# A change to a kernel

A Trainium2 kernel in raw Bass. Each change is traced through the code before it is run; then its result is given, and at the end why.

## The inputs

From the reference program:

~~~python
D_MODEL = 1024
BATCH = 1
SEQ = 512
DEPTH = 1
S5_GROUPS = 16
S5_GROUP_DIM = 16
S5_WIDTH = S5_GROUPS * S5_GROUP_DIM
S5_STATE = 64
S5_DT_MIN = 1e-3
S5_DT_MAX = 1e-1
MLSTM_HEADS = 4
MLSTM_HEAD_DIM = 96
MLSTM_WIDTH = MLSTM_HEADS * MLSTM_HEAD_DIM
MLSTM_CHUNK = 128
CONV_WIDTH = 4
FOX_HEADS = 6
FOX_HEAD_DIM = 64
FOX_WIDTH = FOX_HEADS * FOX_HEAD_DIM
FOX_BLOCK = 128
N_BRANCHES = 3
FFN_HIDDEN = -(-8 * D_MODEL // (3 * 256)) * 256
EPS = 1e-6
IN_SIZES = (S5_WIDTH,
            MLSTM_WIDTH,
            MLSTM_WIDTH,
            MLSTM_WIDTH,
            MLSTM_HEADS,
            MLSTM_HEADS,
            FOX_WIDTH,
            FOX_WIDTH,
            FOX_WIDTH,
            FOX_HEADS,
            N_BRANCHES * D_MODEL)
N_IN = S5_WIDTH + 3 * MLSTM_WIDTH + 2 * MLSTM_HEADS + 3 * FOX_WIDTH + FOX_HEADS + N_BRANCHES * D_MODEL
kernel_name = 'hybrid_s5_mlstm_fox_adaln'
~~~

The reference program's inputs, by name, type and shape:

~~~text
x: float32 [1, 512, 1024]
c: float32 [1, 1024]
mod_w: float32 [1, 1024, 6144]
mod_b: float32 [1, 6144]
norm1_g: float32 [1, 1024]
norm2_g: float32 [1, 1024]
w_in: float32 [1, 1024, 5646]
b_in: float32 [1, 5646]
s5_a_re: float32 [1, 16, 64]
s5_a_im: float32 [1, 16, 64]
s5_log_dt: float32 [1, 16]
s5_b_re: float32 [1, 16, 64, 16]
s5_b_im: float32 [1, 16, 64, 16]
s5_c_re: float32 [1, 16, 16, 64]
s5_c_im: float32 [1, 16, 16, 64]
s5_d: float32 [1, 256]
s5_w_glu: float32 [1, 256, 256]
mlstm_conv_w: float32 [1, 4, 384]
mlstm_conv_b: float32 [1, 384]
mlstm_wq: float32 [1, 4, 96, 96]
mlstm_wk: float32 [1, 4, 96, 96]
mlstm_norm_g: float32 [1, 384]
w_up_s5: float32 [1, 256, 1024]
w_up_mlstm: float32 [1, 384, 1024]
w_up_fox: float32 [1, 384, 1024]
w_out: float32 [1, 1024, 1024]
ffn_w1: float32 [1, 1024, 2816]
ffn_w3: float32 [1, 1024, 2816]
ffn_w2: float32 [1, 2816, 1024]
final_g: float32 [1024]
~~~

## The kernel

This version passes the check below. Parts that the changes do not touch are left out, as marked.

~~~python
import math
from contextlib import ExitStack
import concourse.bass as bass
from concourse import mybir
F32 = mybir.dt.float32
F32R = mybir.dt.float32r
I32 = mybir.dt.int32
ALU = mybir.AluOpType
ACT = mybir.ActivationFunctionType
AX = mybir.AxisListType
P = 128
D = 1024
KB = D // P
# ... lines 14 to 19 left out
NS5 = S5W // GD * NST // P
MH, MD = 4, 96
# ... lines 22 to 25 left out
MAGIC = 1.5 * 2.0 ** 23
TWO_PI = 2.0 * math.pi
C1 = 6.28125
C2 = 0.0019352436065673828
C3 = TWO_PI - C1 - C2
# ... lines 31 to 57 left out
def build(nc, x, c, mod_w, mod_b, norm1_g, norm2_g, w_in, b_in, a_re, a_im, log_dt, b_re, b_im,
# ... lines 59 to 61 left out
    with es:
# ... lines 63 to 66 left out
        def sem(name):
            return es.enter_context(nc.semaphore(name))
# ... lines 69 to 76 left out
        ident = sm("ident", [P])
# ... lines 78 to 85 left out
        sp = sm("sp", [26, NS5])
        spi = sm("spi", [NS5], I32)
        th_hi_r = sm("th_hi_r", [NS5], F32R)
# ... lines 89 to 93 left out
        epst = sm("epst", [1])
        halfpi = sm("halfpi", [1])
        warm = sm("warm", [1])
        sel = sm("sel", [10], F32R)
        warm2 = sm("warm2", [1])
# ... lines 99 to 107 left out
        assert small[0] <= 7, small[0]
# ... lines 109 to 117 left out
        tab_c = at("tab_c", [P, NS5, L], F32, 67)
        tab_s = at("tab_s", [P, NS5, L], F32, 83)
# ... lines 120 to 131 left out
        X = 131
# ... lines 133 to 138 left out
        tpos = at("tpos", [P, L], F32, X + 11.5)
        bT = at("bT", [P, 2, NS5, P], F32, X + 13.5)
# ... lines 141 to 146 left out
        Z = X + 29.5
# ... lines 148 to 160 left out
        negm = at("negm", [MH, L], F32, Z + 38.125)
        bsrc = at("bsrc", [P, 2, NS5, GD], F32, Z + 38.125)
        bbar = at("bbar", [P, 2, NS5 * GD], F32, Z + 39.125)
# ... lines 164 to 168 left out
        tmpp = at("tmpp", [P, L], F32, Z + 44.125)
        macc = at("macc", [P, 2, 256], F32, Z + 44.125)
        modrow = at("modrow", [1, 2, 512], F32, Z + 32.125)
        assert Z + 46.125 <= 207.5
# ... lines 173 to 183 left out
        mt = [at("mt0", [P, 3, L], F32, 115), at("mt1", [P, 3, L], F32, X)]
# ... lines 185 to 192 left out
        sil = at("sil", [P, 2, L], F32, 159)
        aa = at("aa", [P, 2, L], F32, 163)
# ... lines 195 to 201 left out
        assert 171 <= XT
        ps = [es.enter_context(nc.psum_tensor(f"bank{i}", [P, 512], F32)) for i in range(8)]
# ... lines 204 to 232 left out
        s_g2mm = sem("gate2_columns")
        s_modc = sem("mod_columns_ready")
        s_ssq = sem("x_square_sums")
        s_std = sem("std_ready")
        s_xn = sem("x_normalised")
        s_xt = sem("x_transposed")
        s_xnc = sem("x_transposed_copied")
        s_hhi = sem("h_hi_ready")
        s_hs = sem("h_in_float32")
        s_hlo = sem("h_lo_ready")
        s_evac = sem("w_in_chunk_out")
# ... lines 244 to 249 stand in the diff
        s_btc = sem("s5_b_copied")
        s_ct = sem("s5_c_transposed")
        s_ctc = sem("s5_c_placed")
        s_bu = sem("s5_bu_done")
        s_buc = sem("s5_bu_copied")
        s_pool = sem("s5_pool_products")
        s_scan = sem("s5_scans")
        s_state = sem("s5_states")
        s_ymm = sem("s5_y_accumulated")
        s_ypre = sem("s5_y_pre")
        s_gelu = sem("s5_gelu")
        s_glu = sem("s5_glu_product")
        s_glut = sem("s5_glu_tanh")
# ... lines 263 to 268 stand in the diff
        s_conv = sem("conv_ready")
        s_convt = sem("conv_tanh")
        s_cx = sem("conv_silu")
        s_vt = sem("v_transposed")
        s_vc = sem("v_copied")
        s_pad = sem("padding_zeroed")
        s_mqk = sem("mlstm_qk_product")
        s_mqkc = sem("mlstm_qk_copied")
        s_ms = sem("mlstm_scores")
        s_md = sem("mlstm_decay_arguments")
        s_me = sem("mlstm_decays")
# ... lines 280 to 302 left out
        s_x2t = sem("x_retransposed")
        s_x2c = sem("x_retransposed_copied")
        s_up = sem("w_up_gated")
        s_sum = sem("merged_sum")
        s_mhi = sem("merged_hi")
        s_mlo = sem("merged_lo")
        s_col = sem("columns_out")
        s_sq = sem("squares_ready")
        s_sqa = sem("squares_accumulated")
        s_sqmm = sem("squares_summed")
        s_dg = sem("rstd_diagonal")
# ... lines 314 to 320 stand in the diff
        s_sil = sem("silu_ready")
        s_ahi = sem("act_hi_ready")
        s_alo = sem("act_lo_ready")
        s_gf = sem("final_gain_loaded")
        s_fin = sem("x2_transposed")
        s_og = sem("out_gain_applied")
        s_oa = sem("out_first_half_ready")
        s_ot = sem("out_second_half_ready")
        s_out = sem("out_stored")
        block = es.enter_context(nc.Block())
        def win_cols(kind, i):
# ... lines 332 to 341 left out
        assert row == P
        SLOT_LOADS = {}
        count = [0, 0, 0, 0]
        for s in range(S_F1):
            count[s % 4] += 16 * (3 if s == 0 or S_UP <= s < S_OUT else 1)
            SLOT_LOADS[s] = count[s % 4]
        for s in range(S_F1, S_F2 + 24):
            SLOT_LOADS[s] = SLOT_LOADS[s - 4] + 16
        assert S_F1 % 4 == 1 and S_F2 % 4 == 1
        (DT, MAG, EM1, ANG, TH, KQ, SN, SH, CM1, PP, QQ, DEN, CR, CI, T1, T2, THP, TLO, POL,
         T3) = range(20)
# ... lines 353 to 358 stand in the diff
        H2_POOL = (2, 5)
        BT_BANK = (2, 3, 6, 1)
        FBANK = (0, 1, 2, 3, 7, 4, 5, 0)
        @block.sync
        def _(sp_):
            sp_.wait_ge(s_zero, 1)
            sp_.dma_start(rows2[96:104, :], row_view(c[0], 8)).then_inc(s_rows, 16)
            sp_.dma_start(rows2[0:8, :], a_re.rearrange("(i g) n -> i (g n)", g=2)).then_inc(s_rows, 16)
            sp_.dma_start(rows2[32:40, :], a_im.rearrange("(i g) n -> i (g n)", g=2)).then_inc(s_rows, 16)
            sp_.dma_start(ldt2[64:72, :], log_dt.rearrange("(i g) -> i g", g=2)).then_inc(s_rows, 16)
            for src, n, r in ROWS1[5:]:
# ... lines 370 to 405 left out
            for e in range(2 * KB):
# ... lines 407 to 420 left out
                for d in range(12):
# ... lines 422 to 425 left out
                    if d >= 3:
                        sp_.wait_ge(s_up, 12 if d < 7 else 3 * KB)
# ... lines 428 to 458 left out
        def _(pool):
            nc.gpsimd.memset(ident[:], 0.0).then_inc(s_const, 1)
# ... lines 461 to 463 left out
            nc.gpsimd.affine_select(out=ident[:], in_=ident[:], compare_op=ALU.not_equal, fill=1.0, base=0,
                                    pattern=[[-1, P]], channel_multiplier=1).then_inc(s_const, 1)
            nc.gpsimd.affine_select(out=negmask[:], in_=negmask[:], compare_op=ALU.is_ge, fill=NEG, base=0,
                                    pattern=[[-1, P]], channel_multiplier=1).then_inc(s_const, 1)
            nc.gpsimd.memset(raw[:, 0], 0.0).then_inc(s_pad, 1)
            nc.gpsimd.iota(tpos[:], pattern=[[1, L]], base=0, channel_multiplier=0,
                           allow_small_or_imprecise_dtypes=True).then_inc(s_const, 1)
            nc.gpsimd.memset(wqk[:], 0.0).then_inc(s_pad, 1)
            T, TS = nc.gpsimd.tensor_tensor, nc.gpsimd.tensor_scalar
            w0 = modA[:, 0]
            pool.wait_ge(s_mod0[0], 16)
            pool.wait_ge(s_cf, 1)
            T(w0, w0, bcast(cf[:], 512), ALU.mult).then_inc(s_modp, 1)
# ... lines 477 to 482 stand in the diff
            for i in range(NS5):
                s_, c_ = tab_s[:, i], tab_c[:, i]
                pool.wait_ge(s_buc, i + 1)
                pool.wait_ge(s_tab, 2 * (i + 1))
                if i:
                    pool.wait_ge(s_state, i)
                nc.gpsimd.tensor_tensor(pb[:, 0], s_, bu[:, 1], ALU.mult).then_inc(s_pool, 1)
                nc.gpsimd.tensor_tensor(pb[:, 1], s_, bu[:, 0], ALU.mult).then_inc(s_pool, 1)
                pool.wait_ge(s_scan, 2 * (i + 1))
                nc.gpsimd.tensor_tensor(pb[:, 0], s_, bu[:, 1], ALU.mult).then_inc(s_pool, 1)
                nc.gpsimd.tensor_tensor(pb[:, 1], s_, bu[:, 0], ALU.mult).then_inc(s_pool, 1)
            for h in range(MH):
                for j in range(NT):
                    pool.wait_ge(s_mp, NT * h + j + 1)
                    dst = pm[:, PJ[j]:PJ[j] + P]
                    nc.gpsimd.affine_select(out=dst, in_=dst, compare_op=ALU.is_ge, fill=0.0, base=0,
                                            pattern=[[1, P]], channel_multiplier=-1).then_inc(s_mk, 1)
            for e in range(2, 18):
                for d in range(12):
                    if MOD_AT[d] == e - 1:
                        pool.wait_ge(s_mprod, d + 1)
# ... lines 504 to 510 stand in the diff
                    pool.wait_ge(s_sum, 2 * n + 1)
                    T(mt[b][:, 0], mt[b][:, 0], mt[b][:, 2], ALU.add).then_inc(s_sum, 1)
                n = e - 11
                if n >= 1:
                    pool.wait_ge(s_sq, n + 1)
                    if n == 1:
                        T(sqa[:], sq[:, 0], sq[:, 1], ALU.add).then_inc(s_sqa, 1)
                    else:
                        pool.wait_ge(s_sqa, n - 1)
                        T(sqa[:], sqa[:], sq[:, n % 2], ALU.add).then_inc(s_sqa, 1)
            for k in H2_POOL:
                pool.wait_ge(s_hf, k + 1)
                T(h_lo[:, k], htm2[:, k % 4], h_hi[:, k].bitcast(F32), ALU.subtract).then_inc(s_hlop, 1)
            step2 = 0
            for blk, c0 in enumerate(range(0, D, 384)):
                n = min(384, D - c0)
                pool.wait_ge(s_h2, KB)
# ... lines 528 to 530 left out
                T(g2w[:, :, 0:n], g2w[:, :, 0:n], bcast(cf[:], n), ALU.mult).then_inc(s_g2, 1)
                for half in (4, 2, 1):
# ... lines 533 to 538 left out
                    T(dst, a, b, ALU.add).then_inc(s_g2, 1)
# ... lines 540 to 542 left out
            for n in range(1, KB - 1):
                pool.wait_ge(s_sq, KB + n + 1)
                if n == 1:
                    T(sqa2[:], sq2[:, 0], sq2[:, 1], ALU.add).then_inc(s_sqa, 1)
                else:
                    pool.wait_ge(s_sqa, KB - 3 + n)
                    T(sqa2[:], sqa2[:], sq2[:, n % 2], ALU.add).then_inc(s_sqa, 1)
        @block.scalar
        def _(act):
            steps = [0]
            def link(ins):
                steps[0] += 1
                ins.then_inc(act_step, 1)
                act.wait_ge(act_step, steps[0])
            A = nc.scalar.activation
            for src, n, r in ROWS1[:5]:
                act.dma_start(rows1[r:r + n, :], src).then_inc(s_rows1, 16)
            act.wait_ge(t_cols, 1)
            A(cf[:], s5c[:, 96:104], ACT.Silu).then_inc(s_cf, 1)
            act.wait_ge(s_x, 16)
            for t in range(NT):
                A(xnT[:, 2 * t:2 * t + 2, :].rearrange("p a b -> p (a b)"), xtok[:, t], ACT.Square,
                  accum_out=ssq[:, t:t + 1]).then_inc(s_ssq, 1)
            act.wait_ge(s_ssq, NT)
            act.wait_ge(s_zero, 4)
            A(rstd[:], ssq[:], ACT.Sqrt, bias=epst[:, 0:1], scale=1.0 / D).then_inc(s_std, 1)
            act.wait_ge(s_scal, 1)
# ... lines 570 to 576 stand in the diff
            def hi(s):
                act.wait_ge(w_loaded[s % 4], SLOT_LOADS[s])
                if s >= 3:
                    act.wait_ge(w_mm, s - 2)
                A(whi[:, s % 3], raw[:, s % 4], ACT.Copy).then_inc(w_hi, 1)
            def evac(s):
                kind, i = A_CHUNKS[s]
                src = ps[s % 2]
                act.wait_ge(w_mm, s + 1)
                if kind == "f":
                    act.wait_ge(s_small, 16 * 16)
                    A(fz[:], src[0:36, :], ACT.Identity, bias=fbias[0:36, 0:1]).then_inc(s_evac, 1)
# ... lines 589 to 608 left out
                else:
                    if i == 0:
                        act.wait_ge(s_state, NS5)
# ... lines 612 to 664 left out
            for t in range(1, S_F1):
# ... lines 666 to 671 left out
                if t < NS5:
# ... lines 673 to 699 left out
                for h in range(MH):
                    a = MQK_AT[h]
                    if t == a + 3:
# ... lines 703 to 705 left out
                        else:
                            act.wait_ge(s_bu, NS5)
# ... lines 708 to 714 left out
                for i in range(2):
                    if t == 33 + 2 * i:
                        act.wait_ge(s_glu, i + 1)
                        act.wait_ge(s_ymm, NS5)
                        A(pb[:, i], ps[(2, 7)[i]][:], ACT.Tanh, scale=0.5).then_inc(s_glut, 1)
                if t == 36:
                    act.wait_ge(s_mvar, 1)
                    A(mrms[:], mrms[:], ACT.Sqrt, bias=epst[:, 0:1], scale=1.0 / MD).then_inc(s_mstd, 1)
# ... lines 723 to 747 left out
                if 0 <= n < KB:
                    act.wait_ge(s_x2t, n + 1)
                    A(xT[:, n], ps[6][:], ACT.Copy).then_inc(s_x2c, 1)
                    for m in ([n - 1] if n else []) + ([n] if n == KB - 1 else []):
                        act.wait_ge(s_sum, 2 * (m + 1))
                        A(m_hi[:, m], mt[m % 2][:, 0], ACT.Copy, scale=0.5).then_inc(s_mhi, 1)
# ... lines 754 to 770 left out
            A(warm[:], epst[:], ACT.Sqrt)
# ... lines 772 to 779 left out
            A(rstd[:], ps[6][:, 0:NT], ACT.Sqrt, bias=epst[:, 0:1], scale=1.0 / D).then_inc(s_std, 1)
# ... lines 781 to 783 left out
                A(whi4[:, s % 4], raw[:, s % 4], ACT.Copy).then_inc(w_hi, 1)
            for k in range(KB):
                b = modc[:, 24 + k:25 + k]
                act.wait_ge(s_h2, k + 1)
                if k in H2_POOL:
                    A(htm2[:, k % 4], htmp[:, k % 4], ACT.Identity, bias=b)
                A(h_hi[:, k], htmp[:, k % 4], ACT.Identity, bias=b).then_inc(s_hf, 1)
            for s in range(S_F1 + 2, S_F1 + 4):
                act.wait_ge(w_loaded[s % 4], SLOT_LOADS[s])
                A(whi4[:, s % 4], raw[:, s % 4], ACT.Copy).then_inc(w_hi, 1)
            def silu_pair(i, u):
# ... lines 795 to 801 stand in the diff
                    silu_pair(i, u)
                    for w in range(2):
                        s = S_F1 + 4 + 2 * u + w
                        act.wait_ge(w_loaded[s % 4], SLOT_LOADS[s] + i * 16)
                        act.wait_ge(w_mm, i * 4 + (s - 3))
                        A(whi4[:, s % 4], raw[:, s % 4], ACT.Copy).then_inc(w_hi, 1)
            def hi_w2(q):
                s = S_F2 + q
                nk = W2K[q % 3]
                act.wait_ge(w_loaded[s % 4], SLOT_LOADS[s])
                act.wait_ge(w_mm, s - 3)
                A(whi4[:, s % 4, 0:nk], raw[:, s % 4, 0:nk], ACT.Copy).then_inc(w_hi, 1)
            def square2(n):
                act.wait_ge(s_col, KB + n + 1)
                if n >= 2:
                    act.wait_ge(s_sqa, KB - 2 + max(1, n - 2))
                A(sq2[:, n % 2], xT[:, n], ACT.Square).then_inc(s_sq, 1)
            for n in (NF - 2, NF - 1):
# ... lines 820 to 826 stand in the diff
                    hi_w2(1)
            for q in range(2, 24):
                hi_w2(q)
# ... lines 830 to 836 stand in the diff
            for t in range(NT):
                act.wait_ge(s_std, 4)
                act.wait_ge(s_og, t + 1)
                A(otok[:, t, 0:512], otok[:, t, 0:512], ACT.Copy, scale=rstd[:, t:t + 1]).then_inc(s_oa, 1)
        @block.vector
        def _(dve):
            V = nc.vector
            steps = [0]
            def link(ins):
                steps[0] += 1
                ins.then_inc(dve_step, 1)
                dve.wait_ge(dve_step, steps[0])
            V.memset(rows2[:], 0.0).then_inc(s_zero, 1)
            V.memset(fbias[:], 0.0).then_inc(s_zero, 1)
# ... lines 851 to 856 stand in the diff
            dve.wait_ge(t_rows, 1)
            V.tensor_copy(s5c[:], ps[4][:, 0:P]).then_inc(t_cols, 1)
            dve.wait_ge(t_cols, 1)
            def c_(n):
                return sp[:, n]
            are, aim, ldt = s5c[:, 0:8], s5c[:, 32:40], s5c[:, 64:72]
            def tt(o, a, b, op):
                link(V.tensor_tensor(o, a, b, op))
            def ts(o, a, s1, s2, op0, op1=None):
                link(V.tensor_scalar(o, a, s1, s2, op0, op1) if op1 is not None
                     else V.tensor_scalar(o, a, s1, None, op0))
            def stt(o, a, s1, b, op0, op1):
                link(V.scalar_tensor_tensor(out=o, in0=a, scalar=s1, in1=b, op0=op0, op1=op1))
            def exact_exp(o, om1, src):
                ln2_hi, ln2_lo = 0.693359375, math.log(2.0) - 0.693359375
                ts(c_(T1), src, -200.0, 200.0, ALU.max, ALU.min)
                ts(c_(KQ), c_(T1), 1.0 / math.log(2.0), MAGIC, ALU.mult, ALU.add)
                ts(c_(KQ), c_(KQ), MAGIC, None, ALU.subtract)
                stt(c_(T1), c_(KQ), -ln2_hi, c_(T1), ALU.mult, ALU.add)
                stt(c_(T1), c_(KQ), -ln2_lo, c_(T1), ALU.mult, ALU.add)
                ts(c_(POL), c_(T1), 1.0 / math.factorial(8), None, ALU.mult)
                for n in range(7, 0, -1):
                    stt(c_(POL), c_(POL), 1.0 / math.factorial(n), c_(T1), ALU.add, ALU.mult)
                ts(c_(KQ), c_(KQ), 127.0, None, ALU.add)
                ts(spi[:], c_(KQ), 0.0, 255.0, ALU.max, ALU.min)
                ts(spi[:], spi[:], 23, None, ALU.logical_shift_left)
# ... lines 883 to 890 left out
            tt(c_(ANG), c_(DT), aim, ALU.mult)
            ts(c_(KQ), c_(ANG), 1.0 / TWO_PI, MAGIC, ALU.mult, ALU.add)
            ts(c_(KQ), c_(KQ), MAGIC, None, ALU.subtract)
            for part in (C1, C2, C3):
                stt(c_(ANG), c_(KQ), -part, c_(ANG), ALU.mult, ALU.add)
            V.tensor_scalar(c_(TH), c_(ANG), -3.1415925, 3.1415925, ALU.max, ALU.min).then_inc(s_scal, 1)
            dve.wait_ge(s_scal, 1)
            ts(c_(THP), c_(TH), 1.0 / TWO_PI, None, ALU.mult)
            link(V.tensor_copy(th_hi_r[:], c_(THP)))
            f_hi = th_hi_r[:].bitcast(F32)
            ts(c_(TLO), f_hi, -C1, None, ALU.mult)
# ... lines 902 to 908 stand in the diff
                ts(r, r, MAGIC, None, ALU.subtract)
                stt(r, tpos[:], f_hi[:, i:i + 1], r, ALU.mult, ALU.subtract)
                stt(r, tpos[:], sp[:, TLO, i:i + 1], r, ALU.mult, ALU.add)
                V.tensor_scalar(r, r, -0.5, 0.5, ALU.max, ALU.min).then_inc(s_ang, 1)
            dve.wait_ge(s_const, 6)
            angles(0)
            dve.wait_ge(s_std, 1)
            link(V.reciprocal(rstd[:], rstd[:]))
            for t in range(NT):
                V.tensor_scalar(xtok[:, t], xtok[:, t], rstd[:, t:t + 1], None, ALU.mult).then_inc(s_xn, 1)
            dve.wait_ge(t_rows, 2)
# ... lines 920 to 929 left out
            ts(c_(CM1), c_(T1), -2.0, None, ALU.mult)
# ... lines 931 to 943 left out
            tt(c_(CI), c_(T1), c_(T2), ALU.subtract)
# ... lines 945 to 948 left out
            def spread(t, q, ut, half):
                b0 = (q * NS5 + 4 * ut) * P
# ... lines 951 to 953 left out
            for q in range(2):
                tt(b3[0], bsrc[:, q], cr, ALU.mult)
                tt(b3[1], bsrc[:, 1 - q], ci, ALU.mult)
                for ut in range(2):
                    for half in range(2):
                        rows = slice(64 * half, 64 * half + 64)
                        V.tensor_tensor(spread(bpad, q, ut, half), b3[0][rows, 4 * ut:4 * ut + 4],
                                        b3[1][rows, 4 * ut:4 * ut + 4],
                                        ALU.add if q else ALU.subtract).then_inc(s_bpad, 1)
# ... lines 963 to 981 left out
            ts(w2m[:, 0], w2m[:, 0], cf[:, 0:1], None, ALU.mult)
# ... lines 983 to 992 left out
            def lo(s):
                dve.wait_ge(w_hi, s + 1)
                V.tensor_tensor(wlo[:, s % 4], raw[:, s % 4], whi[:, s % 3].bitcast(F32),
                                ALU.subtract).then_inc(w_lo, 1)
# ... lines 997 to 1005 left out
            for k in range(KB):
# ... lines 1007 to 1014 left out
                V.tensor_tensor(h_lo[:, k], hs[:, k % 2], h_hi[:, k].bitcast(F32), ALU.subtract).then_inc(s_hlo, 1)
            lo(2)
            def s5_first(i):
# ... lines 1018 to 1022 left out
                link(V.tensor_tensor(pr, tab_c[:, i], bu[:, 0], ALU.mult))
                link(V.tensor_tensor(pi, tab_c[:, i], bu[:, 1], ALU.mult))
# ... lines 1025 to 1027 left out
                link(V.tensor_tensor(pi, pi, pb[:, 1], ALU.subtract))
                decay = sp[:, MAG, i:i + 1].broadcast_to([P, L])
                V.tensor_tensor_scan(bu[:, 0], decay, pr, 0.0, ALU.mult, ALU.add).then_inc(s_scan, 1)
                V.tensor_tensor_scan(bu[:, 1], decay, pi, 0.0, ALU.mult, ALU.add).then_inc(s_scan, 1)
            def s5_second(i):
                pr, pi = pa[:, i % 2, 0], pa[:, i % 2, 1]
                dve.wait_ge(s_scan, 2 * (i + 1))
                link(V.tensor_tensor(pr, tab_c[:, i], bu[:, 0], ALU.mult))
                link(V.tensor_tensor(pi, tab_c[:, i], bu[:, 1], ALU.mult))
                dve.wait_ge(s_pool, 4 * i + 3)
                link(V.tensor_tensor(pr, pr, pb[:, 0], ALU.subtract))
                dve.wait_ge(s_pool, 4 * i + 4)
                V.tensor_tensor(pi, pi, pb[:, 1], ALU.add).then_inc(s_state, 1)
            def forget_rows():
                link(V.memset(rt[:], 0.0))
                dve.wait_ge(s_ln, 1)
                link(V.scalar_tensor_tensor(out=lf[:], in0=fz[0:10, :], scalar=0.0, in1=lf[:],
                                            op0=ALU.min, op1=ALU.subtract))
                link(V.tensor_tensor_scan(fcum[:], ones[0:10, 0:1].broadcast_to([10, L]), lf[:], 0.0,
                                          ALU.mult, ALU.add))
                link(V.tensor_copy(rt[0:MH, :], fz[32:36, :]))
                link(V.tensor_tensor(rt[0:MH, :], rt[0:MH, :], fcum[0:MH, :], ALU.subtract))
# ... lines 1050 to 1062 stand in the diff
                    return vec[:, V_CW + 3 * tap + i:V_CW + 3 * tap + i + 1]
                link(V.tensor_scalar(cx[:, i], mqk[:, i], wc(3), vec[:, V_CB + i:V_CB + i + 1],
                                     ALU.mult, ALU.add))
                for back in range(1, 4):
                    ins = V.scalar_tensor_tensor(out=cx[:, i, back:L], in0=mqk[:, i, 0:L - back],
                                                 scalar=wc(3 - back), in1=cx[:, i, back:L],
                                                 op0=ALU.mult, op1=ALU.add)
                    if back < 3:
                        link(ins)
                    else:
                        ins.then_inc(s_conv, 1)
            m_bank = {0: (3, 0), 1: (4, 0), 3: (4, 384), 2: (7, 0)}
# ... lines 1075 to 1114 left out
            def nft_row(t):
                if t >= 2:
                    dve.wait_ge(s_fs, FH * (t - 1))
                ln = P * (t + 1)
                if t == 0:
                    dve.wait_ge(s_ms, NT * MH)
                    link(V.tensor_scalar(nft[:], ones[0:42, 0:2].unsqueeze(2).broadcast_to([42, 2, L]), 0.0, None,
                                         ALU.mult))
                else:
                    dve.wait_ge(s_nft, t)
                v, n_hi = tmpp[0:10, 0:ln], nft[0:10, t % 2, 0:ln]
                link(V.tensor_scalar(v, fcum[:, 0:ln], fcum[:, P * t:P * t + 1], -1.0, ALU.subtract, ALU.mult))
                link(V.tensor_copy(n_hi, v))
                V.tensor_tensor(nft[32:42, t % 2, 0:ln], v, n_hi.bitcast(F32), ALU.subtract).then_inc(s_nft, 1)
# ... lines 1129 to 1137 left out
            def fox_out(t):
                dve.wait_ge(s_fe, FH * (t + 1))
                link(V.reciprocal(rinv[:, FH * t:FH * t + FH], rsum[:, FH * t:FH * t + FH]))
                dve.wait_ge(s_fv, FH * (t + 1))
                if t:
                    dve.wait_ge(s_fot, t)
                else:
                    dve.wait_ge(s_nft, NT)
                V.tensor_tensor(fo[:].rearrange("p (h n) -> p h n", n=FD),
                                ps[6][:, 0:FW].rearrange("p (h n) -> p h n", n=FD),
                                bcast(rinv[:, FH * t:FH * t + FH], FD), ALU.mult).then_inc(s_fo, 1)
            def fox_out_copy(t):
                dve.wait_ge(s_fot, t + 1)
                V.tensor_copy(fox[:, :, t * P:(t + 1) * P],
                              ps[5][:, 0:FW].rearrange("p (i n) -> p i n", n=P)).then_inc(s_foc, 1)
            def fox_lo(t):
                dve.wait_ge(s_yhi, 5 + t + 1)
                sl = slice(t * P, (t + 1) * P)
                V.tensor_tensor(yf_lo[:, :, sl], fox[:, :, sl], yf_hi[:, :, sl].bitcast(F32),
                                ALU.subtract).then_inc(s_ylo, 1)
            def merge_lo(n):
                dve.wait_ge(s_mhi, n + 1)
                V.scalar_tensor_tensor(out=m_lo[:, n], in0=mt[n % 2][:, 0], scalar=0.5,
                                       in1=m_hi[:, n].bitcast(F32), op0=ALU.mult,
                                       op1=ALU.subtract).then_inc(s_mlo, 1)
            def residual(n, bank, g0):
# ... lines 1164 to 1175 stand in the diff
                if t - 3 in S5_AT:
                    s5_first(S5_AT.index(t - 3))
                if t - 4 in S5_AT:
                    s5_second(S5_AT.index(t - 4))
                if t in (9, 11, 13):
                    conv((t - 9) // 2)
                if t in (10, 12, 14):
                    i = (t - 10) // 2
                    dve.wait_ge(s_convt, i + 1)
                    V.scalar_tensor_tensor(out=cx[:, i], in0=ctmp[:], scalar=1.0, in1=cx[:, i],
                                           op0=ALU.add, op1=ALU.mult).then_inc(s_cx, 1)
# ... lines 1187 to 1207 left out
                if t == 38:
                    for i in range(2):
                        dve.wait_ge(s_yhi, i + 1)
                        V.scalar_tensor_tensor(out=ys_lo[:, i], in0=y5[:, i], scalar=0.5,
                                               in1=ys_hi[:, i].bitcast(F32), op0=ALU.mult,
                                               op1=ALU.subtract).then_inc(s_ylo, 1)
                if t == 39:
                    m_out(0)
                    m_out(1)
                if t == 41:
                    m_out(2)
                if t == 42:
                    for i in range(3):
                        dve.wait_ge(s_yhi, 2 + i + 1)
# ... lines 1222 to 1237 stand in the diff
                    fox_out_copy(3)
                    for tt_ in range(NT):
                        fox_lo(tt_)
                n = t - S_UP - 3
                if 0 <= n < KB:
                    if n:
                        merge_lo(n - 1)
                    if n >= 2:
                        dve.wait_ge(s_mhi, n - 1)
                    dve.wait_ge(w_mm, S_UP + n + 1)
                    banks = ((0, 1, 2), (3, 4, 7))[n % 2]
                    for b in range(3):
                        V.scalar_tensor_tensor(out=mt[n % 2][:, b], in0=gates[:, 8 * b + n], scalar=1.0,
# ... lines 1251 to 1256 stand in the diff
                    V.tensor_tensor(modc[:, 16:24], ps[5][:, 0:8], vec[:, V_MOD + 16:V_MOD + 24],
                                    ALU.add).then_inc(s_modc, 1)
                if t == S_UP + MOD_AT[7] + 3:
                    dve.wait_ge(s_modmm, 8)
                    link(V.tensor_tensor(modc[:, 32:40], ps[7][:, 0:8], vec[:, V_MOD + 32:V_MOD + 40], ALU.add))
                    V.scalar_tensor_tensor(out=gs2[:], in0=modc[:, 32:40], scalar=1.0, in1=vec[:, V_N2:V_N2 + 8],
                                           op0=ALU.add, op1=ALU.mult).then_inc(s_gs2, 1)
                n = t - S_OUT - 3
                if 0 <= n < KB:
                    if n == 0:
                        dve.wait_ge(s_modc, 3)
# ... lines 1268 to 1283 left out
            def h2_lo(k):
                dve.wait_ge(s_hf, k + 1)
                V.scalar_tensor_tensor(out=h_lo[:, k], in0=htmp[:, k % 4], scalar=modc[:, 24 + k:25 + k],
                                       in1=h_hi[:, k].bitcast(F32), op0=ALU.add, op1=ALU.subtract
                                       ).then_inc(s_hlo, 1)
            def lo4(s):
                dve.wait_ge(w_hi, s + 1)
                V.tensor_tensor(wlo[:, s % 4], raw[:, s % 4], whi4[:, s % 4].bitcast(F32),
                                ALU.subtract).then_inc(w_lo, 1)
            dve.wait_ge(s_std, 2)
            link(V.reciprocal(rstd[:], rstd[:]))
            V.tensor_tensor(dg[:], ident[:].unsqueeze(1).broadcast_to([P, NT, P]), bcast(rstd[:], P),
# ... lines 1296 to 1298 left out
            for k in range(KB):
                dve.wait_ge(s_x1g, k + 1)
                if k >= 4:
                    dve.wait_ge(s_hf, k - 3)
                    dve.wait_ge(s_hlo, KB + k - 3 - sum(j <= k - 4 for j in H2_POOL))
                V.tensor_tensor(htmp[:, k % 4], x1g[:, k], ps[2][:], ALU.mult).then_inc(s_h2, 1)
                if k and k - 1 not in H2_POOL:
                    h2_lo(k - 1)
            h2_lo(KB - 1)
            lo4(S_F1 + 1)
            lo4(S_F1 + 2)
            lo4(S_F1 + 3)
# ... lines 1311 to 1318 stand in the diff
                for u in range(2):
                    n = i * 2 + u
                    act_product(n, u, lambda a: a[:, bass.ds(n, 1), :].rearrange("p a b -> p (a b)"))
                    for w in range(2):
                        s = S_F1 + 4 + 2 * u + w
                        dve.wait_ge(w_hi, i * 4 + (s + 1))
                        V.tensor_tensor(wlo[:, s % 4], raw[:, s % 4], whi4[:, s % 4].bitcast(F32),
                                        ALU.subtract).then_inc(w_lo, 1)
            def lo_w2(q):
                s = S_F2 + q
                nk = W2K[q % 3]
                dve.wait_ge(w_hi, s + 1)
                V.tensor_tensor(wlo[:, s % 4, 0:nk], raw[:, s % 4, 0:nk], whi4[:, s % 4, 0:nk].bitcast(F32),
                                ALU.subtract).then_inc(w_lo, 1)
# ... lines 1333 to 1360 left out
        def _(pe):
# ... lines 1362 to 1370 left out
            tr(ps[4][:, 0:P], rows2[:], ident[:]).then_inc(t_rows, 1)
            pe.wait_ge(s_rows1, 16 * len(ROWS1))
            tr(ps[5][:, 0:P], rows1[:], ident[:]).then_inc(t_rows, 1)
            pe.wait_ge(s_xn, NT)
            for k in range(KB):
                if k >= 4:
                    pe.wait_ge(s_xnc, k - 3)
                for t in range(NT):
                    ins = tr(ps[k % 4][:, t * P:(t + 1) * P], xtok[:, t, k * P:(k + 1) * P], ident[:])
# ... lines 1380 to 1395 left out
            def b_transposes(g):
# ... lines 1397 to 1399 left out
                for j in range(4):
                    b0 = (q * NS5 + 4 * ut + j) * P
                    ins = tr(ps[BT_BANK[g]][:, j * P:(j + 1) * P], bpad[:, b0:b0 + P], ident[:])
# ... lines 1403 to 1411 left out
            for q in range(2):
                for ut in range(2):
                    c0 = (2 * q + ut) * P
                    ins = tr(ps[4][:, c0:c0 + P], cdup[:, q, ut].rearrange("p a b -> p (a b)"), ident[:])
# ... lines 1416 to 1429 left out
            def s5_y(i):
# ... lines 1431 to 1436 left out
                for q in range(2):
                    b0 = (q * NS5 + i) * P
# ... lines 1439 to 1441 left out
            def v_transposes(v):
# ... lines 1443 to 1448 left out
                for t in range(NT):
                    ins = tr(ps[6][:, t * P:(t + 1) * P], vtmp[:, v % 2, t * P:(t + 1) * P], ident[:])
# ... lines 1451 to 1457 left out
                    pe.wait_ge(s_mh, h - 1)
                parts = [(e, part[1]) for e, part in enumerate(HEAD_PARTS) if part[0] == h]
                for q, bank in enumerate((2, 5)):
                    for n, (e, tile) in enumerate(parts):
                        ins = mm(ps[bank][0:MD, :], wqk[:, 6 * q + e, :], cx[:, tile], start=(n == 0),
                                 stop=(n == len(parts) - 1))
                ins.then_inc(s_mqk, 1)
            def m_scores(h):
                if h:
                    pe.wait_ge(s_md, NT * h)
                else:
# ... lines 1469 to 1474 stand in the diff
                    pe.wait_ge(s_mp, NT * h)
                for j in range(NT):
                    b, c0 = {0: (3, 0), 1: (4, 0), 3: (4, 384), 2: (7, 0)}[j]
                    mm(ps[b][:, c0:c0 + L - P * j], kr[:, h % 2, j * P:(j + 1) * P], qr[:, h % 2, j * P:L],
                       start=True, stop=True).then_inc(s_ms, 1)
            def m_numerators(h):
                pe.wait_ge(s_mk, NT * (h + 1))
                pe.wait_ge(s_pad, 3)
                if h < MH - 1:
                    pe.wait_ge(s_mqkc, 2 * (h + 2))
                for t in range(NT):
# ... lines 1486 to 1500 left out
            def m_transposes(i):
# ... lines 1502 to 1505 left out
                for t in range(NT):
                    ins = tr(ps[(2, 7, 2)[i]][:, t * P:(t + 1) * P], hall[:, t, i * P:(i + 1) * P], ident[:])
                ins.then_inc(s_mt, 1)
            def fox_scores(n):
# ... lines 1510 to 1518 left out
                mm(b, sel[0:42, MH + h:MH + h + 1].broadcast_to([42, P]), nft[:, t % 2, 0:ln],
# ... lines 1520 to 1522 left out
            def fox_transposes(n, outs):
# ... lines 1524 to 1531 left out
                for j in range(t + 1):
                    ins = tr(ps[5][:, j * P:(j + 1) * P], pf[:, n % 2, j * P:(j + 1) * P], ident[:])
# ... lines 1534 to 1543 left out
            def fox_out_transposes(t, copied):
# ... lines 1545 to 1548 left out
                for i in range(3):
                    ins = tr(ps[5][:, i * P:(i + 1) * P], fo[:, i * P:(i + 1) * P], ident[:])
# ... lines 1551 to 1557 left out
            def jobs(t):
                if t == 5:
                    pe.wait_ge(s_rt, 1)
                    pe.wait_ge(s_ctc, 8)
                    for i in range(NT):
                        ins = tr(ps[6][:, i * 36:(i + 1) * 36], rt[:, i * P:(i + 1) * P], ident[0:36, 0:36])
# ... lines 1564 to 1624 left out
            for n in range(KB):
# ... lines 1626 to 1633 left out
                else:
                    pe.wait_ge(s_up, 3 * (n - 1))
# ... lines 1636 to 1650 left out
                for t in range(NT):
                    ins = tr(ps[6][:, t * P:(t + 1) * P], xtok2[:, t, n * P:(n + 1) * P], ident[:])
# ... lines 1653 to 1660 left out
            for n in range(KB):
                s = S_OUT + n
                pe.wait_ge(w_lo, s + 1)
                pe.wait_ge(*((s_up, 3 * (KB - 1)) if n < 2 else (s_col, n - 1)))
# ... lines 1665 to 1670 left out
                if n == 0:
                    pe.wait_ge(s_up, 3 * KB)
                late_mod(KB + n)
            pe.wait_ge(s_x2c, KB)
            pe.wait_ge(s_sqa, KB - 2)
            pe.wait_ge(s_sq, KB)
            sum_squares(sqa, sq[:, (KB - 1) % 2], 0)
            pe.wait_ge(s_dg, 1)
            mm(ps[2][:], ones[:], dg[:].rearrange("p t n -> p (t n)"), start=True, stop=True).then_inc(s_rb, 1)
            with pe.Fori(0, NF // 2) as i:
                for u in range(2):
                    for w in range(2):
# ... lines 1683 to 1689 stand in the diff
                                    pe.wait_ge(s_hlop, H2_POOL.index(k) + 1)
                                else:
                                    pe.wait_ge(s_hlo, KB + k + 1 - sum(j < k for j in H2_POOL))
                            ins = split_mm(ps[2 * u + w][:], whi4[:, s % 4, k], wlo[:, s % 4, k], h_hi[:, k],
                                           h_lo[:, k], k == 0, k == KB - 1)
                        ins.then_inc(w_mm, 1)
            pe.wait_ge(s_g2, 12)
            for m in range(KB):
                ins = mm(ps[7][:, 16 + m:17 + m], g2a[:, m * P:(m + 1) * P], ones[:, 0:1], start=True, stop=True)
            ins.then_inc(s_g2mm, 1)
            with pe.Fori(0, 2) as i:
# ... lines 1701 to 1713 left out
            for g in range(2 * NT):
# ... lines 1715 to 1724 left out
                for i in range(4):
                    ins = tr(ps[FBANK[g]][:, i * P:(i + 1) * P], xT[:, 4 * half + i, t * P:(t + 1) * P], ident[:])
# ... lines 1727 to 1747 left out
~~~

## The check

Each version is built for the chip and then run in the instruction-level simulator with its race detector on. The run must end, and the outputs must be finite and agree with the reference within bounds. A version can fail by a data race, a semaphore race, a deadlock, NaN or inf, wrong values, a read of memory that it has not written, or a refusal by the build. The simulator fills memory that was never written with NaN and refuses most reads of bytes that still belong to an earlier tile. The race detector takes semaphore waits and drains, with what follows from them, as order. Queue order serves between TensorE's matmuls and transposes, except in the row-tile case below; on another engine it does not order a compute instruction's write after an earlier compute instruction's read, whatever the distance. It also counts as data races, when nothing orders them, two engines on one PSUM bank and 32-partition quadrant, reads included; two matmuls from different row tiles of one tiling mode into one bank and quadrant; and two Pool instructions in which different Q7 cores both read or both write the same 16 partitions, the cores being counted from each operand's start partition. A wait on an engine's compute instruction covers its earlier compute instructions. Most reads of SBUF or PSUM bytes last written under another tensor's name are refused, padding included.

## Change 1, to the kernel above

~~~diff
--- before.py
+++ after.py
@@ -244,6 +244,7 @@
         s_scal = sem("s5_scalar_inputs")
         s_trig = sem("s5_trig")
         s_ang = sem("s5_angles")
+        s_angp = sem("s5_angle_steps_pool")
         s_tab = sem("s5_tables")
         s_bpad = sem("s5_b_placed")
         s_bt = sem("s5_b_transposed")
@@ -263,6 +264,7 @@
         s_y5 = sem("s5_y_ready")
         s_ln = sem("log_sigmoid_parts")
         s_rt = sem("token_rows_ready")
+        s_rows_m = sem("m_rows_in_parts")
         s_rtt = sem("token_rows_transposed")
         s_gt = sem("token_columns_ready")
         s_emt = sem("exp_minus_m")
@@ -314,7 +316,8 @@
         s_gs2 = sem("scale2_ready")
         s_x1g = sem("x1_scaled")
         s_rb = sem("rstd_broadcast")
-        s_h2 = sem("x1_and_act_products")
+        s_h2 = sem("x1_over_rms")
+        s_act = sem("act_products")
         s_hf = sem("h2_hi_ready")
         s_hlop = sem("h2_lo_ready_pool")
         s_halfb = sem("scaled_biases_ready")
@@ -353,6 +356,8 @@
         S5_AT = [3 + 2 * i for i in range(NS5)]
         MQK_AT = [18 + 3 * h for h in range(MH)]
         FOX_AT = 31
+        TAB0 = 4
+        ANG_STEPS = 7
         MOD_AT = (3, 4, 5, 7, 8, 9, 10, 11, 11, 12, 12, 13)
         MOD_SLOT = (0, 1, 2, 3, 4, 5, 2, 6, 7, 8, 3, 4)
         MOD_COL = (2048, 2304, 2560, 2816, 4096, 4352, 4608, 4864, 3072, 3328, 3584, 3840)
@@ -477,6 +482,22 @@
             for n, half in enumerate((4, 2, 1)):
                 pool.wait_ge(s_modp, n + 1)
                 T(w0[:, 0:half], w0[:, 0:half], w0[:, half:2 * half], ALU.add).then_inc(s_modp, 1)
+            pool.wait_ge(s_scal, 2)
+            step = 0
+            for i in range(TAB0, NS5):
+                r, u = tab_c[:, i], tmpp[:]
+                for ins in (lambda: TS(r, tpos[:], sp[:, THP, i:i + 1], MAGIC, ALU.mult, ALU.add),
+                            lambda: TS(r, r, MAGIC, None, ALU.subtract),
+                            lambda: TS(u, tpos[:], th_hi_r[:, i:i + 1].bitcast(F32), None, ALU.mult),
+                            lambda: T(r, u, r, ALU.subtract),
+                            lambda: TS(u, tpos[:], sp[:, TLO, i:i + 1], None, ALU.mult),
+                            lambda: T(r, r, u, ALU.add),
+                            lambda: TS(r, r, -0.5, 0.5, ALU.max, ALU.min)):
+                    if step:
+                        pool.wait_ge(s_angp, step)
+                    ins().then_inc(s_angp, 1)
+                    step += 1
+            assert step == ANG_STEPS * (NS5 - TAB0)
             pool.wait_ge(s_mod1, 4)
             nc.gpsimd.memset(vm[:, :, :, MD], 1.0).then_inc(s_pad, 1)
             nc.gpsimd.memset(qpad[:], 0.0).then_inc(s_pad, 1)
@@ -504,7 +525,7 @@
                         w = modr[MOD_SLOT[d]]
                         T(w[:, 0:4], w[:, 0:4], w[:, 4:8], ALU.add).then_inc(s_mhalf, 1)
                 n = e - 3
-                if 0 <= n < KB:
+                if 0 <= n < KB - 1:
                     pool.wait_ge(s_up, 3 * (n + 1))
                     b = n % 2
                     T(mt[b][:, 0], mt[b][:, 0], mt[b][:, 1], ALU.add).then_inc(s_sum, 1)
@@ -570,7 +591,10 @@
             A(sp[:, SN], sp[:, TH], ACT.Sin).then_inc(s_trig, 1)
             A(sp[:, SH], sp[:, TH], ACT.Sin, scale=0.5).then_inc(s_trig, 1)
             def table(i):
-                act.wait_ge(s_ang, i + 1)
+                if i < TAB0:
+                    act.wait_ge(s_ang, i + 1)
+                else:
+                    act.wait_ge(s_angp, ANG_STEPS * (i - TAB0 + 1))
                 A(tab_s[:, i], tab_c[:, i], ACT.Sin, scale=TURN).then_inc(s_tab, 1)
                 link(A(tab_c[:, i], tab_c[:, i], ACT.Abs))
                 A(tab_c[:, i], tab_c[:, i], ACT.Sin, bias=halfpi[:, 0:1], scale=-TURN).then_inc(s_tab, 1)
@@ -795,7 +819,7 @@
                 n = i * 2 + u
                 act.wait_ge(w_mm, n * 2 + (S_F1 + 1))
                 A(sil[:, u], ps[2 * u][:], ACT.Silu).then_inc(s_sil, 1)
-                act.wait_ge(s_h2, n + (KB + 1))
+                act.wait_ge(s_act, n + 3)
                 A(a_hi[:, bass.ds(n, 1), :].rearrange("p a b -> p (a b)"), aa[:, u], ACT.Copy).then_inc(s_ahi, 1)
             with act.Fori(0, NF // 2 - 1) as i:
                 for u in range(2):
@@ -820,7 +844,7 @@
                 u = n % 2
                 act.wait_ge(w_mm, n * 2 + S_F1 + 1)
                 A(sil[:, u], ps[2 * u][:], ACT.Silu).then_inc(s_sil, 1)
-                act.wait_ge(s_h2, n + (KB + 1))
+                act.wait_ge(s_act, n + 3)
                 A(a_hi[:, n], aa[:, u], ACT.Copy).then_inc(s_ahi, 1)
                 if u == 0:
                     hi_w2(0)
@@ -830,7 +854,7 @@
                 if q % 3 == 0 and q >= 6:
                     square2(q // 3 - 2)
             square2(KB - 2)
-            A(warm2[:], epst[:], ACT.Sqrt)
+            A(warm[:], epst[:], ACT.Sqrt)
             square2(KB - 1)
             act.wait_ge(s_sqmm, 2)
             A(rstd[:], ps[6][:, 8:8 + NT], ACT.Sqrt, bias=epst[:, 0:1], scale=1.0 / D).then_inc(s_std, 1)
@@ -851,6 +875,7 @@
             V.memset(epst[:], EPS).then_inc(s_zero, 1)
             V.memset(halfpi[:], math.pi / 2).then_inc(s_zero, 1)
             V.memset(bpad[:, 0:2048], 0.0).then_inc(s_zero, 1)
+            V.memset(warm2[:], 0.0).then_inc(s_act, 2)
             dve.wait_ge(s_rows, 16 * 4)
             V.tensor_copy(rows2[64:72, :].rearrange("i (g n) -> i g n", g=2),
                           bcast(ldt2[64:72, :], NST)).then_inc(s_ldt, 1)
@@ -902,7 +927,8 @@
             tt(c_(TLO), c_(TLO), c_(TH), ALU.add)
             for part in (C2, C3):
                 stt(c_(TLO), f_hi, -part, c_(TLO), ALU.mult, ALU.add)
-            ts(c_(TLO), c_(TLO), 1.0 / TWO_PI, None, ALU.mult)
+            V.tensor_scalar(c_(TLO), c_(TLO), 1.0 / TWO_PI, None, ALU.mult).then_inc(s_scal, 1)
+            dve.wait_ge(s_scal, 2)
             def angles(i):
                 r = tab_c[:, i]
                 ts(r, tpos[:], sp[:, THP, i:i + 1], MAGIC, ALU.mult, ALU.add)
@@ -1050,13 +1076,15 @@
                 link(V.tensor_tensor_scan(negm[:], rt[0:MH, :], rt[0:MH, :], 0.0, ALU.max, ALU.max))
                 link(V.tensor_tensor(rt[32:36, :], negm[:], fcum[0:MH, :], ALU.add))
                 link(V.tensor_scalar(rt[32:36, :], rt[32:36, :], -1.0, None, ALU.mult))
-                link(V.tensor_scalar(negm[:], negm[:], -1.0, None, ALU.mult))
+                V.tensor_scalar(negm[:], negm[:], -1.0, None, ALU.mult).then_inc(s_rt, 1)
+            def m_rows():
+                dve.wait_ge(s_rt, 1)
                 link(V.tensor_scalar(negr[:], ones[0:36, 0:1].broadcast_to([36, L]), 0.0, None, ALU.mult))
                 link(V.tensor_copy(negr[0:MH, :], negm[:]))
                 link(V.tensor_tensor(negr[32:36, :], negm[:], negr[0:MH, :].bitcast(F32), ALU.subtract))
                 link(V.tensor_scalar(sel[0:42, :], ones[0:42, 0:1].broadcast_to([42, 10]), 0.0, None, ALU.mult))
                 link(V.tensor_copy(sel[0:10, :], ident[0:10, 0:10]))
-                V.tensor_copy(sel[32:42, :], ident[32:42, 32:42]).then_inc(s_rt, 1)
+                V.tensor_copy(sel[32:42, :], ident[32:42, 32:42]).then_inc(s_rows_m, 1)
             def conv(i):
                 dve.wait_ge(s_evac, A_CHUNKS.index(("mqk", i)) + 1)
                 def wc(tap):
@@ -1164,12 +1192,20 @@
                 V.scalar_tensor_tensor(out=xT[:, n], in0=ps[bank][:], scalar=modc[:, g0 + n:g0 + n + 1],
                                        in1=xT[:, n], op0=ALU.mult, op1=ALU.add).then_inc(s_col, 1)
             for t in range(1, S_F1):
+                if t == 39:
+                    nft_row(3)
+                if t in (39, 42, 45):
+                    fox_out((t - 39) // 3)
+                if t in (41, 44):
+                    fox_out_copy((t - 41) // 3)
                 if t >= 3:
                     lo(t)
-                if t < NS5:
+                if t < TAB0:
                     angles(t)
                 if t == 5:
                     forget_rows()
+                if t == 21:
+                    m_rows()
                 if t == 8:
                     dve.wait_ge(s_rtt, 1)
                     V.tensor_copy(gt[:].rearrange("p t n -> p (t n)"), ps[6][:, 0:NT * 36]).then_inc(s_gt, 1)
@@ -1222,16 +1258,12 @@
                         V.scalar_tensor_tensor(out=ym_lo[:, i], in0=hm[:, i], scalar=ngh[:, i:i + 1],
                                                in1=ym_hi[:, i].bitcast(F32), op0=ALU.mult,
                                                op1=ALU.subtract).then_inc(s_ylo, 1)
-                if t in (32, 34, 36, 39):
-                    nft_row({32: 0, 34: 1, 36: 2, 39: 3}[t])
+                if t in (32, 34, 36):
+                    nft_row((t - 32) // 2)
                 p = t - FOX_AT - 3
                 if 0 <= p < 12:
                     fox_max(2 * p)
                     fox_max(2 * p + 1)
-                if t in (39, 42, 45):
-                    fox_out((t - 39) // 3)
-                if t in (41, 44):
-                    fox_out_copy((t - 41) // 3)
                 if t == NA + 2:
                     fox_out_copy(2)
                     fox_out(3)
@@ -1251,6 +1283,10 @@
                                                in1=ps[banks[b]][:], op0=ALU.add, op1=ALU.mult
                                                ).then_inc(s_up, 1)
                     if n == KB - 1:
+                        m0 = mt[n % 2]
+                        for b in (1, 2):
+                            dve.wait_ge(*((s_up, 3 * KB) if b == 1 else (s_sum, 2 * n + 1)))
+                            V.tensor_tensor(m0[:, 0], m0[:, 0], m0[:, b], ALU.add).then_inc(s_sum, 1)
                         merge_lo(n)
                 if t == S_OUT + 3:
                     dve.wait_ge(s_modmm, 4)
@@ -1311,8 +1347,8 @@
             def act_product(n, u, dst):
                 dve.wait_ge(s_sil, n + 1)
                 dve.wait_ge(w_mm, n * 2 + (S_F1 + 2))
-                V.tensor_tensor(aa[:, u], sil[:, u], ps[2 * u + 1][:], ALU.mult).then_inc(s_h2, 1)
-                dve.wait_ge(s_h2, n + (KB + 1))
+                V.tensor_tensor(aa[:, u], sil[:, u], ps[2 * u + 1][:], ALU.mult).then_inc(s_act, 1)
+                dve.wait_ge(s_act, n + 3)
                 dve.wait_ge(s_ahi, n + 1)
                 V.tensor_tensor(dst(a_lo), aa[:, u], dst(a_hi).bitcast(F32), ALU.subtract).then_inc(s_alo, 1)
             with dve.Fori(0, NF // 2 - 1) as i:
@@ -1469,6 +1505,7 @@
                     pe.wait_ge(s_vc, 6)
                     pe.wait_ge(s_ypre, 2)
                     pe.wait_ge(s_buc, NS5)
+                    pe.wait_ge(s_rows_m, 1)
                 mm(ps[6][:], sel[0:36, h:h + 1].broadcast_to([36, P]), negr[:], start=True, stop=True)
                 pe.wait_ge(s_mqkc, 2 * (h + 1))
                 if h:
@@ -1683,7 +1720,9 @@
                         s = S_F1 + 2 * u + w
                         pe.wait_ge(w_lo, i * 4 + (s + 1))
                         if w == 0:
-                            pe.wait_ge(s_h2, i * 2 + (KB - 1 + u))
+                            pe.wait_ge(s_act, i * 2 + (1 + u))
+                            if u == 1:
+                                pe.wait_ge(s_h2, KB)
                         for k in range(KB):
                             if u == 0 and w == 0:
                                 if k in H2_POOL:
~~~

### Trace

1. Hunks in order.
 - New semaphores `s_angp`, `s_rows_m`, `s_act`; constants `TAB0 = 4`, `ANG_STEPS = 7`.
 - Pool: 28 angle steps into `tab_c[:, 4..7]` with scratch `tmpp`.
 - Pool: the merge sum runs for n = 0..6 only.
 - ACT: `table(i)` waits on `s_angp` for i ≥ 4; `silu_pair` and the tail wait on `s_act, n + 3`; the second warm-up writes `warm`.
 - DVE: memset of `warm2` adds 2 to `s_act`; the last TLO op raises `s_scal` to 2; `forget_rows` is split, with `m_rows` at t = 21.
 - DVE: `nft_row(3)`, `fox_out` and `fox_out_copy` move ahead of `lo(t)`; `angles` runs for t < 4; two adds are made for n = 7; `act_product` counts on `s_act`.
 - PE: `m_scores(0)` waits on `s_rows_m`; the up-projection waits on `s_act`, and on `s_h2` for u = 1.

2. Pool angle operands. Does Pool read `tpos`, its own iota result, without a wait? The preceding loop runs `pool.wait_ge(s_modp, n + 1)` up to 3, on Pool instructions later than the iota. A wait covers the earlier ones, so it is ordered. `sp[:, THP]`, `sp[:, TLO]` and `th_hi_r` come from DVE, and `s_scal` ≥ 2 is raised by the last TLO op, behind linked steps. All operands are SBUF, legal for Pool.

3. Pool angle chain. Every step after the first waits `s_angp, step`. For i = 4 step values are 1..7, and `table(4)` waits 7·1 = 7. For i = 5 it is 14, and for i = 7 it is 28, the total. The next column's write of `u` (step 10) waits 9, after step 6 read the old `u`. Each read of `u` follows its own write. `r` is handed to ACT only after the clamp. The arithmetic matches: `u - r`, then `+ tpos*TLO`, then the clamp to ±0.5.

4. Does `tmpp` meet another user? `macc` sits at the same offset, `Z + 44.125`, and its uses are left out. DVE's printed use of `tmpp` is `nft_row`, t ≥ 32. Pool's last step reaches ACT by `s_angp`, then `s_tab`, Pool's own `s_pool` products and the scans, long before that. What held `tab_c[:, 4:8]` (75 to 83 KiB) earlier is also in left-out lines, and no verdict can rest on it.

5. `s_scal` wait 1 on ACT and DVE: one increment from TH, then one from TLO, both DVE, the second after DVE waits for the first. No different increment can supply value 1.

6. Row split. `negm`'s negation raises `s_rt`, and the `rt` writes before it are linked, so PE's transposes at t = 5 find `rt` complete. `m_rows` waits `s_rt, 1` before reading `negm`. Outside `m_rows`, `negr` and `sel` are first read by `m_scores(0)`, after `s_rows_m`, the last write behind linked ones; `fox_scores` reads `sel` later on PE. `negm` shares bytes with `bsrc` and `bbar`, both consumed before the t loop in the printed lines.

7. Can PE wait for `m_rows` in a circle? `m_scores(0)` already waits `s_ypre, 2`. The last state, `s5_second(7)`, runs at t = 17 + 4 = 21, behind `m_rows` in that iteration. A y that needs all eight states already needs DVE past `m_rows`, so the new wait adds no later dependence. `lo(21)` needs `hi(21)`, hence `w_mm` 19, an earlier chunk.

8. Merge sum for n = 7. Pool's increments total 14, DVE adds two, 16 in all. Could DVE's first increment satisfy ACT's wait of 14 for m = 6 while Pool has only 13? At n = 7 DVE first runs `merge_lo(6)`, waiting `s_mhi, 7`, which ACT raises only after its own wait of 14. So DVE's increments come after both Pool increments. The first add waits `s_up` 24, and the second `s_sum` 15, which covers the first. ACT waits 16 for m = 7, then `merge_lo(7)` waits `s_mhi` 8. No circle: ACT's m = 6 part precedes its m = 7 part.

9. `s_act`. The memset gives 2, and product n makes it n + 3, the value waited on by ACT and DVE. PE waits i·2 + 1 + u: i = 0 gives 1 and 2, met by the memset; i = 1 gives 3 and 4, products 0 and 1, which free banks 0/1 and 2/3. The last trip, i = NF/2 − 1, waits NF − 1 and NF, products NF − 4 and NF − 3. All increments are DVE's. An increment of 2 on a compute instruction: the Trainium skill's overview says compute semaphores go by 1 and DMA by 16; whether a larger step is refused is not stated, so a small risk stays.

10. Removed `s_h2` ≥ 7 before u = 0. Banks 0 and 1 are written there, while `ps[2]` is what DVE reads for `htmp`. The write of bank 2 at u = 1 waits `s_h2, KB`. Before bank 0's first matmul, k = 0 waits `s_hlo` ≥ KB + 1, a DVE instruction behind all earlier DVE reads of banks 0 and 1. `h_lo` readiness keeps its own waits.

11. `warm` written twice by ACT. Between them ACT raises `s_std`, DVE waits `s_std, 2`, and ACT waits `s_h2`, which follows. That orders the second write. `warm2` is only memset now.

12. Fox reorder. Does `fox_out(0)` before `lo(39)` starve PE? It needs `s_fe` 6 and `s_fv` 6 (n = 0..5), plus `s_nft` 4, supplied by `nft_row(3)` just ahead. `nft_row(3)` needs `s_fs` 12, the scores that `fox_max(10)` and `fox_max(11)` use in the same iteration. The maxima for n = 4, 5 were done at p = 2, t = 36. A circle arises only if PE reaches the value matmul of n = 5 behind chunk 39 or behind a score needing `fox_max(10)`. The PE schedule, lines 1551 to 1624, is left out. `fox_out_copy(0)` at t = 41 has the same shape with `s_fot`. `fox_out(3)` at `NA + 2` follows `fox_max(23)` at t = 45 by few iterations, which suggests values trail the maxima closely and leaves slack.

13. Weighing. Counts in the angle chain, `s_act`, `s_sum` and `s_rows_m` come out exactly, and the printed accesses are ordered. The riskiest new access is DVE's `s_sum` increment for n = 7, closed by `dve.wait_ge(s_mhi, n + 1)` in `merge_lo(6)`. Remaining doubts are the fox waits ahead of `lo(t)` (deadlock) and reuse of early bytes by Pool's angles; neither shows a failure. A pass is the forecast.

Verdict before the run: it passes the check (chance of passing: 66 in 100).

### Result

The version passed the check.

## Why change 1 passed

A near version deadlocked:

~~~text
DeadlockException: Deadlock detected!
simulate(): machine quiescent with 29 timeline(s) still parked — deadlock:
  core 0 I-1333: parked on SemWait { wait: SyncWait { sync_type: semaphore, id: 196, ant_name: Some("fox_row_max"), wait_mode: sem_ge_imm, wait_value: Some(11), wait_reg: None }, receive_overhead_ns: 4 }
  core 0 I-2734: parked on SemWait { wait: SyncWait { sync_type: semaphore, id: 194, ant_name: Some("fox_forget_rows"), wait_mode: sem_ge_imm, wait_value: Some(4), wait_reg: None }, receive_overhead_ns: 7 }
[cut]
~~~

From that version to this one:

~~~diff
--- before.py
+++ after.py
@@ -1193,4 +1193,6 @@
                                        in1=xT[:, n], op0=ALU.mult, op1=ALU.add).then_inc(s_col, 1)
             for t in range(1, S_F1):
+                if t == 39:
+                    nft_row(3)
                 if t in (39, 42, 45):
                     fox_out((t - 39) // 3)
@@ -1257,6 +1259,6 @@
                                                in1=ym_hi[:, i].bitcast(F32), op0=ALU.mult,
                                                op1=ALU.subtract).then_inc(s_ylo, 1)
-                if t in (32, 34, 36, 39):
-                    nft_row({32: 0, 34: 1, 36: 2, 39: 3}[t])
+                if t in (32, 34, 36):
+                    nft_row((t - 32) // 2)
                 p = t - FOX_AT - 3
                 if 0 <= p < 12:
~~~

The change puts `fox_out((t - 39) // 3)` ahead of `lo(t)`. At t = 39 that is `fox_out(0)`, whose else branch runs `dve.wait_ge(s_nft, NT)`, so it needs 4. Each `nft_row` raises `s_nft` once on the vector queue. Rows 0 to 2 run at t = 32, 34 and 36, giving 3; the fourth must come before the wait. `if t == 39:` with `nft_row(3)`, printed just above, supplies it.

The near version still called `nft_row` for 39 after `fox_out(0)`, lower in the same iteration. An in-order engine parked on a wait cannot reach its own later increment. The message shows a park on `fox_forget_rows` at 4, the name that fits `s_nft`; likely I-2734 is this vector wait. The park on `fox_row_max` at 11 fits too: at t = 39, p = 5, so `fox_max(10)` also sat behind the blocked wait. That I-1333 waits for it is likely, as its engine is not named.

Apart from its own linked steps, `nft_row(3)` itself waits only for `s_nft` 3, already met, and `s_fs` 12. The pass shows `s_fs` 12, `s_fe` 6 and `s_fv` 6 arrive without `lo(39)`. The rule comes from the code and the message.

On a chip. No chip run of this version is shown, and a pass in the simulator leaves that open.

The trace in hindsight. The forecast was right. Step 12 decided it: `s_nft` 4 is "supplied by `nft_row(3)` just ahead", the line the near version lacks there.

One claim in it is false: "A circle arises only if PE reaches the value matmul of n = 5 behind chunk 39 or behind a score needing `fox_max(10)`". `nft_row(3)` also waits `s_fs` 12 and `fox_out(0)` waits `s_fe` 6, both now ahead of `lo(39)`, so a score of n = 10 or 11 behind chunk 39 would close a circle too.

Steps 4, 6 and 12 lean on left-out lines: byte neighbours, the uses of `bbar`, the tensor queue's schedule. The pass settles, for the simulator, the fox waits, the reuse of early bytes and the increment of 2 in step 9.

To carry over. When a block that waits on a semaphore is moved earlier in an engine's loop body, count that semaphore's increments on the same queue up to the new position; any the wait needs must move ahead with it.
